# Moving the residual addition into the MoE accumulators from the tensor engine to the vector engine

A Trainium2 kernel in raw Bass, reviewed for correctness before it was run.

## The reference

~~~python
import math
import jax, jax.numpy as jnp
from jax import lax
import numpy as np
D_MODEL = 1024
BATCH = 1
SEQ = 256
DEPTH = 1
ATT_HEADS = 8
ATT_HEAD_DIM = 64
ATT_WIDTH = ATT_HEADS * ATT_HEAD_DIM
MOBA_BLOCK = 256
MOBA_TOPK = 3
MOBA_QBLOCK = 16
ROPE_THETA = 10000.0
HGRN_HEADS = 4
HGRN_KEY_DIM = 128
HGRN_VAL_DIM = 128
HGRN_FDIM = HGRN_HEADS * HGRN_KEY_DIM
HGRN_VDIM = HGRN_HEADS * HGRN_VAL_DIM
HGRN_CHUNK = 64
N_EXPERTS = 32
TOP_K = 4
D_EXPERT = 1024
SWIGLU_LIMIT = 7.0
SWIGLU_ALPHA = 1.702
MOE_BLOCK = 128
RMS_EPS = 1e-6
NEG = -1e30
IN_WIDTHS = [ATT_WIDTH, ATT_WIDTH, ATT_WIDTH,
             HGRN_FDIM, HGRN_FDIM, HGRN_VDIM, HGRN_VDIM,
             D_MODEL, D_MODEL]
D_IN = sum(IN_WIDTHS)
IN_SPLITS = list(np.cumsum(IN_WIDTHS)[:-1].tolist())
kernel_name = 'hybrid_moba_hgrn2_moe_block'
def rmsnorm(x, w):
    xf = x.astype(jnp.float32)
    y = xf * lax.rsqrt(jnp.mean(xf * xf, axis=-1, keepdims=True) + RMS_EPS)
    return (y * w.astype(jnp.float32)).astype(x.dtype)
def apply_rope(t, pos):
    dh = t.shape[-1]
    half = dh // 2
    inv = ROPE_THETA ** (-(jnp.arange(half, dtype=jnp.float32) * 2.0 / dh))
    ang = pos.astype(jnp.float32)[:, None] * inv[None, :]
    cos, sin = jnp.cos(ang), jnp.sin(ang)
    tf = t.astype(jnp.float32)
    t1, t2 = tf[..., :half], tf[..., half:]
    out = jnp.concatenate([t1 * cos - t2 * sin, t2 * cos + t1 * sin], axis=-1)
    return out.astype(t.dtype)
def moba_attention(q, k, v):
    B, H, S, Dh = q.shape
    nb = -(-S // MOBA_BLOCK)
    pad = nb * MOBA_BLOCK - S
    kp = jnp.pad(k, ((0, 0), (0, 0), (0, pad), (0, 0)))
    vp = jnp.pad(v, ((0, 0), (0, 0), (0, pad), (0, 0)))
    kb = kp.reshape(B, H, nb, MOBA_BLOCK, Dh)
    vb = vp.reshape(B, H, nb, MOBA_BLOCK, Dh)
    cnt = jnp.minimum(S - jnp.arange(nb) * MOBA_BLOCK, MOBA_BLOCK).astype(jnp.float32)
    kmean = kb.astype(jnp.float32).sum(axis=3) / cnt[None, None, :, None]
    k_sel = min(MOBA_TOPK, nb)
    scale = Dh ** -0.5
    bi = jnp.arange(B)[:, None, None, None]
    hi = jnp.arange(H)[None, :, None, None]
    def one_qblock(qi):
        q0 = qi * MOBA_QBLOCK
        qblk = lax.dynamic_slice_in_dim(q, q0, MOBA_QBLOCK, axis=2).astype(jnp.float32)
        cur = q0 // MOBA_BLOCK
        qpos = q0 + jnp.arange(MOBA_QBLOCK)
        gate = jnp.einsum('bhqd,bhnd->bhqn', qblk, kmean)
        gate = jnp.where(jnp.arange(nb)[None, None, None, :] < cur, gate, NEG)
        _, sel = lax.top_k(gate, k_sel)
        sel_ok = sel < cur
        ks = kb[bi, hi, sel]
        vs = vb[bi, hi, sel]
        s_sel = jnp.einsum('bhqd,bhqjkd->bhqjk', qblk, ks) * scale
        s_sel = jnp.where(sel_ok[..., None], s_sel, NEG).reshape(B, H, MOBA_QBLOCK, k_sel * MOBA_BLOCK)
        ko = lax.dynamic_slice_in_dim(kp, cur * MOBA_BLOCK, MOBA_BLOCK, axis=2)
        vo = lax.dynamic_slice_in_dim(vp, cur * MOBA_BLOCK, MOBA_BLOCK, axis=2)
        kpos = cur * MOBA_BLOCK + jnp.arange(MOBA_BLOCK)
        s_own = jnp.einsum('bhqd,bhkd->bhqk', qblk, ko) * scale
        s_own = jnp.where(kpos[None, :] <= qpos[:, None], s_own, NEG)
        p = jax.nn.softmax(jnp.concatenate([s_sel, s_own], axis=-1), axis=-1)
        p_sel = p[..., :k_sel * MOBA_BLOCK].reshape(B, H, MOBA_QBLOCK, k_sel, MOBA_BLOCK)
        p_own = p[..., k_sel * MOBA_BLOCK:]
        out = (jnp.einsum('bhqjk,bhqjkd->bhqd', p_sel, vs)
               + jnp.einsum('bhqk,bhkd->bhqd', p_own, vo))
        return out.astype(q.dtype)
    outs = lax.map(one_qblock, jnp.arange(S // MOBA_QBLOCK))
    return outs.transpose(1, 2, 0, 3, 4).reshape(B, H, S, Dh)
def hgrn2(q_in, f_in, i_in, g_in, lb, norm_w):
    B, S, _ = q_in.shape
    H, dk, dv, C = HGRN_HEADS, HGRN_KEY_DIM, HGRN_VAL_DIM, HGRN_CHUNK
    nc = S // C
    qf = jax.nn.silu(q_in.astype(jnp.float32))
    f = lb.astype(jnp.float32) + (1.0 - lb.astype(jnp.float32)) * jax.nn.sigmoid(f_in.astype(jnp.float32))
    logf = jnp.log(f)
    kf = 1.0 - f
    iv = i_in.astype(jnp.float32)
    def to_chunks(t, d):
        return t.reshape(B, nc, C, H, d).transpose(1, 0, 3, 2, 4)
    causal = jnp.tril(jnp.ones((C, C), dtype=bool))
    def step(state, xs):
        qc, kc, ic, lc = xs
        b = jnp.cumsum(lc, axis=2)
        diff = b[:, :, :, None, :] - b[:, :, None, :, :]
        decay = jnp.exp(jnp.where(causal[None, None, :, :, None], diff, -jnp.inf))
        attn = jnp.einsum('bhtd,bhsd,bhtsd->bhts', qc, kc, decay)
        o = (jnp.einsum('bhts,bhsv->bhtv', attn, ic)
             + jnp.einsum('bhtd,bhdv->bhtv', qc * jnp.exp(b), state))
        b_last = b[:, :, -1:, :]
        state = (jnp.exp(b_last[:, :, 0, :])[..., None] * state
                 + jnp.einsum('bhsd,bhsv->bhdv', kc * jnp.exp(b_last - b), ic))
        return state, o
    s0 = jnp.zeros((B, H, dk, dv), jnp.float32)
    _, o = lax.scan(step, s0, (to_chunks(qf, dk), to_chunks(kf, dk), to_chunks(iv, dv), to_chunks(logf, dk)))
    o = o.transpose(1, 0, 3, 2, 4).reshape(B, S, H, dv)
    o = o * lax.rsqrt(jnp.mean(o * o, axis=-1, keepdims=True) + RMS_EPS)
    o = o * norm_w.astype(jnp.float32).reshape(H, dv)
    o = o.reshape(B, S, H * dv) * jax.nn.silu(g_in.astype(jnp.float32))
    return o.astype(q_in.dtype)
def moe_ffn(h, router_w, router_b, w_gate_up, b_gate_up, w_down, b_down):
    B, S, D = h.shape
    T = B * S
    A = T * TOP_K
    hf = h.reshape(T, D)
    logits = (hf @ router_w).astype(jnp.float32) + router_b.astype(jnp.float32)
    top_v, top_e = lax.top_k(logits, TOP_K)
    top_w = jax.nn.softmax(top_v, axis=-1)
    e_flat = top_e.reshape(A)
    w_flat = top_w.reshape(A)
    tok_flat = jnp.repeat(jnp.arange(T, dtype=jnp.int32), TOP_K)
    order = jnp.argsort(e_flat)
    e_sorted = e_flat[order]
    counts = jnp.bincount(e_flat, length=N_EXPERTS)
    start = jnp.cumsum(counts) - counts
    padded = (counts + MOE_BLOCK - 1) // MOE_BLOCK * MOE_BLOCK
    pend = jnp.cumsum(padded)
    pstart = pend - padded
    dest = pstart[e_sorted] + (jnp.arange(A) - start[e_sorted])
    P = A + N_EXPERTS * MOE_BLOCK
    nblk = P // MOE_BLOCK
    row_tok = jnp.zeros((P,), jnp.int32).at[dest].set(tok_flat[order])
    row_w = jnp.zeros((P,), jnp.float32).at[dest].set(w_flat[order])
    blk_e = jnp.minimum(jnp.sum((jnp.arange(nblk) * MOE_BLOCK)[:, None] >= pend[None, :], axis=1), N_EXPERTS - 1)
    xg = hf[row_tok].reshape(nblk, MOE_BLOCK, D)
    def expert_block(args):
        xb, e = args
        gu = xb @ w_gate_up[e] + b_gate_up[e]
        gate = jnp.minimum(gu[:, 0::2], SWIGLU_LIMIT)
        up = jnp.clip(gu[:, 1::2], -SWIGLU_LIMIT, SWIGLU_LIMIT)
        glu = gate * jax.nn.sigmoid(gate * SWIGLU_ALPHA)
        return ((up + 1.0) * glu) @ w_down[e] + b_down[e]
    yg = lax.map(expert_block, (xg, blk_e)).reshape(P, D)
    out = jnp.zeros((T, D), jnp.float32).at[row_tok].add(yg.astype(jnp.float32) * row_w[:, None])
    return out.astype(h.dtype).reshape(B, S, D)
def setup_inputs(seed: int = 0) -> dict:
    key = jax.random.key(seed)
    ks = jax.random.split(key, 16)
    f32 = jnp.float32
    nrm = lambda k, shape, s: jax.random.normal(k, shape, f32) * s
    return {
        'x': jax.random.normal(ks[0], (BATCH, SEQ, D_MODEL), f32),
        'norm1_w': 1.0 + nrm(ks[1], (DEPTH, D_MODEL), 0.02),
        'w_in': nrm(ks[2], (DEPTH, D_MODEL, D_IN), D_MODEL ** -0.5),
        'moba_up': nrm(ks[3], (DEPTH, ATT_WIDTH, D_MODEL), ATT_WIDTH ** -0.5),
        'hgrn_lb_logits': nrm(ks[4], (DEPTH + 1, HGRN_FDIM), 0.1),
        'hgrn_norm_w': 1.0 + nrm(ks[5], (DEPTH, HGRN_VDIM), 0.02),
        'hgrn_up': nrm(ks[6], (DEPTH, HGRN_VDIM, D_MODEL), HGRN_VDIM ** -0.5),
        'w_out': nrm(ks[7], (DEPTH, D_MODEL, D_MODEL), D_MODEL ** -0.5),
        'norm2_w': 1.0 + nrm(ks[8], (DEPTH, D_MODEL), 0.02),
        'router_w': nrm(ks[9], (DEPTH, D_MODEL, N_EXPERTS), D_MODEL ** -0.5),
        'router_b': nrm(ks[10], (DEPTH, N_EXPERTS), 0.01),
        'w_gate_up': nrm(ks[11], (DEPTH, N_EXPERTS, D_MODEL, 2 * D_EXPERT), D_MODEL ** -0.5),
        'b_gate_up': nrm(ks[12], (DEPTH, N_EXPERTS, 2 * D_EXPERT), 0.01),
        'w_down': nrm(ks[13], (DEPTH, N_EXPERTS, D_EXPERT, D_MODEL), D_EXPERT ** -0.5),
        'b_down': nrm(ks[14], (DEPTH, N_EXPERTS, D_MODEL), 0.01),
        'final_norm_w': 1.0 + nrm(ks[15], (D_MODEL,), 0.02),
    }
def reference(x, norm1_w, w_in, moba_up, hgrn_lb_logits, hgrn_norm_w, hgrn_up, w_out,
              norm2_w, router_w, router_b, w_gate_up, b_gate_up, w_down, b_down, final_norm_w):
    B, S, D = x.shape
    pos = jnp.arange(S, dtype=jnp.int32)
    lb_table = jnp.cumsum(jax.nn.softmax(hgrn_lb_logits.astype(jnp.float32), axis=0), axis=0)
    def heads(t):
        return t.reshape(B, S, ATT_HEADS, ATT_HEAD_DIM).transpose(0, 2, 1, 3)
    for l in range(DEPTH):
        h = rmsnorm(x, norm1_w[l])
        proj = h @ w_in[l]
        q_a, k_a, v_a, q_b, f_b, i_b, g_b, gate_a, gate_b = jnp.split(proj, IN_SPLITS, axis=-1)
        q_a = apply_rope(heads(q_a), pos)
        k_a = apply_rope(heads(k_a), pos)
        y_a = moba_attention(q_a, k_a, heads(v_a)).transpose(0, 2, 1, 3).reshape(B, S, ATT_WIDTH)
        y_b = hgrn2(q_b, f_b, i_b, g_b, lb_table[l], hgrn_norm_w[l])
        mixed = (jax.nn.sigmoid(gate_a) * (y_a @ moba_up[l])
                 + jax.nn.sigmoid(gate_b) * (y_b @ hgrn_up[l]))
        x = x + mixed @ w_out[l]
        h2 = rmsnorm(x, norm2_w[l])
        x = x + moe_ffn(h2, router_w[l], router_b[l], w_gate_up[l], b_gate_up[l], w_down[l], b_down[l])
    return rmsnorm(x, final_norm_w)
_drawn_inputs = setup_inputs
def setup_inputs(seed=0):
    import zlib
    import numpy as np
    out = dict(_drawn_inputs(seed))
    spreads = {}
    factors = {'hgrn_lb_logits': 3.13,
     'hgrn_norm_w': 2.697,
     'b_gate_up': 8.0,
     'b_down': 8.0,
     'final_norm_w': 2.867}
    for name, (base, spread) in spreads.items():
        noise = np.random.default_rng([zlib.crc32(name.encode()), seed]).standard_normal(out[name].shape)
        drawn = base * np.exp(spread * noise) if base else spread * noise
        out[name] = __import__('jax').numpy.asarray(drawn.astype(out[name].dtype))
    for name, factor in factors.items():
        out[name] = (out[name] * factor).astype(out[name].dtype)
    return out
~~~

## The kernel before

This version passed the check below.

Parts that the change does not touch are left out, as marked.

~~~python
import concourse.bass as bass
from concourse import mybir
from contextlib import ExitStack
F32 = mybir.dt.float32
F32R = mybir.dt.float32r
I32 = mybir.dt.int32
ALU = mybir.AluOpType
ACT = mybir.ActivationFunctionType
AX = mybir.AxisListType
P = 128
T = 256
TT = T // P
D = 1024
KD = D // P
HEADS, DH = 8, 64
GH, GK = 4, 128
CHUNK = 64
E = 32
TOPK = 4
CAP = 64
ROUNDS = T // CAP
DE = 1024
LIMIT, ALPHA = 7.0, 1.702
EPS = 1e-6
NEG = -1e30
BANKS = 8
SLOTS = 12
PAIRS = E // 2
SCALE = DH ** -0.5
GROUP = 512
RING = 3
QA, KA, VA, QB, FB, IB, GB, GA0, GA1, GB0, GB1 = range(11)
LEVELS = [6, 5, 4, 3, 2, 1, 0]
NMASK = 7
DIAG = 6
LOADS = [FB, QB, QA, KA, VA, IB, GB, GA0, GA1, GB0, GB1, "mu", "hu", "wo0", "wo1"]
GATES = [("g0", GB, 0), ("g1", GB, 1)] + [(f"ga{j}", GA0 + j // 2, j % 2) for j in range(4)] + \
    [(f"gb{j}", GB0 + j // 2, j % 2) for j in range(4)]
PIECES = [(FB, 1, "dve", ("C", 0), None), (QB, 0, "dve", ("C", 1), None), (QB, 1, "dve", ("B", 1), "f0")] + \
# ... lines 40 to 47 left out
AT_PIECE = {(p[0], p[1]): n for n, p in enumerate(PIECES)}
# ... lines 49 to 73 left out
OWN_BANK = {"wo00": 0, "wo10": 1, "wo01": 2, "x1T00": 3, "x1T10": 4, "x1T01": 5, "wo11": 0, "lg0": 1, "lg1": 3, "x1T11": 4,
            "pos0": 5, "pos1": 2, "all": 7, "wT": 6}
OWN_BANK.update({"hu0": 2, "hu1": 3, "mT0": 4, "hu2": 5, "mT1": 2, "hu3": 3, "mT2": 6, "mT3": 7})
UNITS = bank_units()
AT_UNIT = {name: n for n, (name, _) in enumerate(UNITS)}
BANK_OF = [OWN_BANK.get(name, n % BANKS) for n, (name, _) in enumerate(UNITS)]
BANK_USER = {UNITS[n][0]: [UNITS[m][0] for m in range(n) if BANK_OF[m] == BANK_OF[n]][-1:] for n in range(len(UNITS))}
# ... lines 81 to 84 left out
class Steps:
# ... lines 86 to 93 left out
    def settle(self):
        self.eng.wait_ge(*self.last)
def hybrid_block(nc, A, out):
    ctx = ExitStack()
    with ctx:
        def sb(name, shape, dt=F32):
            return ctx.enter_context(nc.sbuf_tensor(name, shape, dt))
        def sem(name):
            return ctx.enter_context(nc.semaphore(name))
        with ExitStack() as early:
            def over(name, pages, dt=F32R):
                return early.enter_context(nc.sbuf_tensor(name, [P, 1024 * pages], dt))[:]
# ... lines 106 to 122 left out
            FRONT = early.enter_context(nc.sbuf_tensor("FRONT", [P, 512], F32))[:]
            MSK = early.enter_context(nc.sbuf_tensor("MSK", [P, 512], I32))[:, 0:NMASK * CHUNK]
            MSK = MSK.rearrange("p (m t) -> p m t", t=CHUNK)
# ... lines 126 to 129 left out
        with ExitStack() as ring:
            ring.enter_context(nc.sbuf_tensor("skip_r", [P, 1024 * (5 + 4 * 6)], F32))
            raw = [ring.enter_context(nc.sbuf_tensor(f"raw{n}", [P, 4096], F32))[:] for n in range(RING)]
        with ExitStack() as later:
            later.enter_context(nc.sbuf_tensor("skip_m0", [P, 1024 * 2], F32))
            bias_parts = later.enter_context(nc.sbuf_tensor("bias_parts", [P, 1024], F32R))[:]
            later.enter_context(nc.sbuf_tensor("skip_m3", [P, 768], F32))
            pick = later.enter_context(nc.sbuf_tensor("pick", [P, 256], F32R))[:].rearrange("p (f g s) -> p f g s", f=2, g=2)
        M = sb("M", [P, 5 * 1024])
        W = sb("W", [P, SLOTS * 4096])
        B = W[:, 10 * 4096:11 * 4096]
        XN = B.rearrange("p (t d) -> p t d", d=D)[:, 0:TT]
        X = sb("X", [P, TT, D])
        CST = sb("CST", [P, 256])
        SMALL = sb("SMALL", [P, 160])
        Z = M[:, 4096:5120]
        EARLY = Z[:, 0:512]
        UCUM_ONES = Z[:, 512:768]
        ROWS, COLS = Z[0:32, 768:896], Z[:, 896:928]
# ... lines 149 to 155 left out
        SF = W[:, 4096:9 * 4096]
# ... lines 157 to 162 left out
        DD = [page(8), page(9)]
        KQ = [page(10), page(11)]
        KX = page(12)
        logf = page(3)
        AT = page(14).rearrange("p (g f t) -> p g f t", g=2 * GH, f=2)
        CT = page(15)[:, 0:512].rearrange("p (h t) -> p h t", h=GH)
# ... lines 169 to 174 left out
        QKT = mpage(0, 2).rearrange("p (a j t) -> p a j t", a=2, j=4)
        qT, kT = QKT[:, 0], QKT[:, 1]
        VI = mpage(2, 2).rearrange("p (a t n) -> p a t n", a=2, t=TT)
        va, ib = VI[:, 0], VI[:, 1]
        HT = mpage(4, 2).rearrange("p (k t) -> p k t", k=KD)
        HT1 = mpage(8, 2).rearrange("p (k t) -> p k t", k=KD)
        SM = mpage(6, 2)[:, 0:1536].rearrange("p (b c) -> p b c", b=4)
# ... lines 182 to 190 left out
        SELT = sb("SELT", [P, T])
        RW = SELT[:].rearrange("p (k e) -> p k e", k=KD)
        RB = EARLY[:, 432:432 + E]
        bias_raw = mpage(7)
        DN_B = mpage(1)[0:E, :]
        FW = X[:, 0, :]
        squares_junk = mpage(7)[:, 512:1024]
        hTe = mpage(0).rearrange("p (k s) -> p k s", k=KD)
        Y = mpage(1)
# ... lines 200 to 202 left out
        OUT = W[:, 2 * 4096:2 * 4096 + 2048].rearrange("p (t d) -> p t d", t=TT)
# ... lines 204 to 214 left out
        def rows_of(tt):
            return X[:, 1 - tt, :]
        def half_rows(tt, half):
            return rows_of(tt)[:, 512 * half:512 * half + 512].rearrange("p (k q) -> p q k", k=4)
        n1w = COLS[:, 0:8]
# ... lines 220 to 234 left out
        CMI = sb("CMI", [1, 1], I32)
# ... lines 236 to 245 left out
        def mixed_chunk_lo(j):
            return mix_lo[j // 2][:, :, P * (j % 2):P * (j % 2) + P]
        def raw_part(what, j, lo=False):
            s, kn = LOADS.index(what) % RING, 4 if what in ("mu", "hu") else KD
            whole = w_lo[s].rearrange("p (k n) -> p k n", k=kn) if lo else (wr4 if kn == 4 else wr8)[s]
            return whole[:, 4 * j:4 * j + 4, :] if what in ("wo0", "wo1") else whole[:, :, 256 * j:256 * j + 256]
        PS = [ctx.enter_context(nc.psum_tensor(f"PS{b}", [P, 512], F32)) for b in range(BANKS)]
        acc = [[PS[2 * t + n] for n in range(2)] for t in range(TT)]
        gu = [PS[4], PS[5]]
        gath, multi = PS[6], PS[7]
# ... lines 256 to 276 left out
        dx_ready, dx_exp, mix_step = sem("dx_ready"), sem("dx_exp"), sem("mix_step")
        round_moved, fin_step = sem("round_moved"), sem("fin_step")
        smax_ready, exp_ready, prob_ready = sem("smax_ready"), sem("exp_ready"), sem("prob_ready")
        osq_ready, rms_ready, sig_ready, yb_ready = (
            sem(n) for n in ("osq_ready", "rms_ready", "sig_ready", "yb_ready"))
        root2_ready, rstd2_ready, xn2_ready = sem("root2_ready"), sem("rstd2_ready"), sem("xn2_ready")
        first_sel_ready, x_regrouped = sem("first_sel_ready"), sem("x_regrouped")
        lgmax_ready, lgexp_ready, mask_ready, wts_ready, rounds_ready = (
            sem(n) for n in ("lgmax_ready", "lgexp_ready", "mask_ready", "wts_ready", "rounds_ready"))
        root3_ready, rstd_ready, out_ready, out_stored, last_y_ready = (
            sem(n) for n in ("root3_ready", "rstd_ready", "out_ready", "out_stored", "last_y_ready"))
        squared, pool_scaled = sem("squared"), sem("pool_scaled")
        ident_loaded = sem("ident_loaded")
        hi_ready, lo_ready = sem("hi_ready"), {"dve": sem("lo_ready_dve"), "pool": sem("lo_ready_pool")}
        hT_hi_ready, hT_lo_ready = sem("hT_hi_ready"), sem("hT_lo_ready")
        mix_hi_ready = sem("mix_hi_ready")
        ya_lo_ready, o_ready, o_hi_ready = sem("ya_lo_ready"), sem("o_ready"), sem("o_hi_ready")
        first_loaded, cst_loaded, router_loaded = sem("first_loaded"), sem("cst_loaded"), sem("router_loaded")
        first_half_used = sem("first_half_used")
        x_free, half_loaded, first_half_loaded = sem("x_free"), sem("half_loaded"), sem("first_half_loaded")
        half_used = {"wo0": sem("half_used_wo0"), "wo1": sem("half_used_wo1")}
        slot_loaded = [sem(f"slot_loaded{m}") for m in range(12)]
        part_loaded = [sem(f"part_loaded{n}") for n in range(3)]
        weights_used = sem("weights_used")
        selw_ready = sem("selw_ready")
        sel_ready, selT_filled, selT_drained = sem("sel_ready"), sem("selT_filled"), sem("selT_drained")
        gath_filled, hTe_ready = sem("gath_filled"), sem("hTe_ready")
        gu_filled, gu_drained = sem("gu_filled"), sem("gu_drained")
        gate_ready, sigm_ready, act_ready = sem("gate_ready"), sem("sigm_ready"), sem("act_ready")
        up_ready = sem("up_ready")
        actT_filled, actT_ready = sem("actT_filled"), sem("actT_ready")
        y_filled, y_ready, moe_done = sem("y_filled"), sem("y_ready"), sem("moe_done")
        def filled(eng, name):
            eng.wait_ge(bank_filled, AT_UNIT[name] + 1)
        def wait_drained(eng, name):
            who, n = drained(name)
            eng.wait_ge(drained_by[who], n)
# ... lines 314 to 326 left out
        def ring(j, m):
            return m
        def by_slots(j, m, first_round):
            return not first_round or j < 2 or j == PAIRS - 1
        def odd_loads(m, first_round, pairs=PAIRS):
            return sum(1 for j in range(pairs) if by_slots(j, m - 1, first_round))
        def unit_src(e, m):
            src = wgu[e + m // 4, m % 4 // 2] if m < 8 else wdn[e + (m - 8) // 2]
# ... lines 335 to 344 left out
        def _(sp):
# ... lines 346 to 352 left out
            for n, what in enumerate(LOADS):
# ... lines 354 to 378 left out
                if n == 1:
# ... lines 380 to 382 left out
                    sp.dma_start(MSK, A["lmask"].rearrange("p (m t) -> p m t", t=CHUNK)).then_inc(lmask_loaded, 16)
            def load_half(m, part, across=False):
                to, src = slots(m), slot_src(0, m)
                if across:
# ... lines 387 to 404 left out
            def used(p, m):
                if m >= 8 and m % 2:
                    sp.wait_ge(y_filled, p * 2 + (m - 8) // 2 + 1)
                elif m % 4 == 3:
                    sp.wait_ge(gu_filled, (p * 2 + m // 4) * 2 + 2)
                else:
                    sp.wait_ge(weights_used, p * 8 + (m - m // 4 if m < 8 else 6 + (m - 8) // 2) + 1)
            def load_pair(p, e, j, first_round, stop=12):
                for m in range(0, stop, 2):
                    if by_slots(j, m, first_round):
                        for n in (m, m + 1):
                            if first_round and j == 1 and n == 0:
                                sp.wait_ge(first_half_used, 1)
                                sp.dma_start(slots(0)[:, 0:2048], slot_src(e, 0)[:, 0:2048]).then_inc(first_half_loaded, 16)
                                used(0, 0)
# ... lines 420 to 423 left out
                    else:
                        for n in (m, m + 1):
                            used(p + (n - SLOTS) // 12, (n - SLOTS) % 12)
                        load_unit(e, j, m)
            last = PAIRS - 1
            for j in range(1, last):
                load_pair(j, 2 * j, j, True)
            load_pair(last, E - 2, last, True, stop=10)
            parts = [(10, 0, 2, slot_loaded[10]), (10, 2, 4, part_loaded[0]),
                     (11, 0, 2, slot_loaded[11]), (11, 2, 3, part_loaded[1]), (11, 3, 4, part_loaded[2])]
            for m, c0, c1, done in parts:
                if c0 == 0:
                    used(last + (m - SLOTS) // 12, (m - SLOTS) % 12)
                sp.dma_start(slots(ring(last, m))[:, 1024 * c0:1024 * c1],
                             slot_src(E - 2, m)[:, 1024 * c0:1024 * c1]).then_inc(done, 16)
            sp.wait_ge(rounds_ready, 1)
            most = sp.value_load(CMI[0:1, 0:1], min_val=0, max_val=T)
            with sp.If(most > CAP):
                with sp.Fori(1, ROUNDS) as r:
                    with sp.If(most > r * CAP):
                        for m in range(12):
                            used(r * PAIRS - 1, m)
                            load(0, 0, m)
                        for j in range(1, PAIRS):
                            load_pair(r * PAIRS + j, 2 * j, j, False)
            sp.wait_ge(x_free, 1)
            sp.dma_start(FW, A["final_norm_w"].unsqueeze(0).to_broadcast([P, D])).then_inc(fw_loaded, 16)
            for (tt, half), ready in (((0, 0), (out_ready, 1)), ((0, 1), (pool_scaled, 1)), ((1, 1), (out_ready, 2))):
                c = slice(512 * half, 512 * half + 512)
                sp.wait_ge(*ready)
                sp.dma_start(out[0, tt * P:(tt + 1) * P, c], OUT[:, tt, c]).then_inc(out_stored, 16)
            sp.wait_ge(out_stored, 16 * 2 * TT)
        @block.gpsimd
        def _(pool):
            st = Steps(pool, pool_step)
            st.did(nc.gpsimd.memset(reset, 1.0))
            st.settle()
            nc.gpsimd.memset(reset.rearrange("p (c t) -> p c t", t=CHUNK)[:, :, 0:1], 0.0).then_inc(pool_ready, 1)
            nc.gpsimd.memset(page(14), 0.0).then_inc(pool_ready, 1)
            pool.wait_ge(cst_loaded, 48)
            for raw, units, done in ((qraw, "qa", q_roped), (kraw, "ka", k_roped)):
                for tt in range(TT):
                    wait_drained(pool, f"{units}{tt}")
                    r4 = raw[:, 512 * tt:512 * tt + 512].rearrange("p (h f c) -> p h f c", h=HEADS, f=2)
                    t1 = rt1[:, 512 * tt:512 * tt + 512].rearrange("p (h f c) -> p h f c", h=HEADS, f=2)
# ... lines 469 to 477 left out
                    nc.gpsimd.tensor_tensor(r4[:, :, 0, :], t1[:, :, 0, :], t2[:, :, 0, :], ALU.subtract)
                    st.did(nc.gpsimd.tensor_tensor(r4[:, :, 1, :], t1[:, :, 1, :], t2[:, :, 1, :], ALU.add), done)
            pool.wait_ge(k_roped, TT)
            pool.wait_ge(at_moved, 1)
# ... lines 482 to 498 left out
        def _(se):
# ... lines 500 to 701 left out
            def drain_y(i, b):
# ... lines 703 to 705 left out
                nc.scalar.copy(Y[rows, 512:1024], multi[64:128, :]).then_inc(y_ready, 1)
            def pair(p, last=False):
                expert(p * 2, 0)
                se.wait_ge(selT_filled, p + 1)
                nc.scalar.copy(selT, gath[:, 0:T]).then_inc(selT_drained, 1)
                expert(p * 2 + 1, 1)
# ... lines 712 to 747 left out
        def _(ve):
# ... lines 749 to 834 left out
            def cross_differences():
                b3, dx = h3(bcum), h3(KX)
                C = CHUNK
                st.did(v.tensor_tensor(dx[:, :, C:2 * C], b3[:, :, 2 * C - 1:2 * C].to_broadcast([P, GH, C]),
                                       b3[:, :, C:2 * C], ALU.subtract), dx_ready)
            def cross_factors():
                kx, kq, k3, q3 = (h3(a) for a in (KX, KQ[0], kf, qs))
                dx = h3(KX)
                C = CHUNK
# ... lines 844 to 969 left out
            def residual(tt, n):
                name = f"wo{tt}{n}"
                filled(ve, name)
                xs = half_rows(tt, n)
                drain(name, v.tensor_tensor(xs, bank(name)[:].rearrange("p (q k) -> p q k", k=4), xs, ALU.add))
            def turned_in():
                filled(ve, "x1T01")
                drain("x1T01", v.tensor_copy(HT[:, 4:8, 0:P], bank("x1T01")[:].rearrange("p (k t) -> p k t", k=4)))
            def highest(tt):
# ... lines 979 to 983 left out
                drain(f"lg{tt}", v.scalar_tensor_tensor(out=lt, in0=bank(f"lg{tt}")[:, 0:E], scalar=rstd[:, tt:tt + 1], in1=RB,
                                                        op0=ALU.mult, op1=ALU.add))
                st.settle()
                st.did(v.max(top8[:, tt, :], lt))
                st.settle()
            def chosen(tt):
# ... lines 990 to 994 left out
                st.did(v.reduce_sum(cgt[:, tt:tt + 1], g, AX.X))
                st.did(v.tensor_tensor_scan(mask[:, tt, :], q, q, 0.0, ALU.add, ALU.bypass))
                st.settle()
                st.did(v.tensor_scalar(need[:, tt:tt + 1], cgt[:, tt:tt + 1], -1.0, float(TOPK), ALU.mult, ALU.add))
                st.settle()
                st.did(v.scalar_tensor_tensor(out=q, in0=mask[:, tt, :], scalar=need[:, tt:tt + 1], in1=q,
                                              op0=ALU.is_le, op1=ALU.mult))
                st.settle()
                st.did(v.tensor_tensor(mask[:, tt, :], g, q, ALU.add), mask_ready)
            def first_places(tt):
                filled(ve, f"pos{tt}")
                st.settle()
                drain(f"pos{tt}", v.scalar_tensor_tensor(out=posm[:, tt, :], in0=bank(f"pos{tt}")[:, 0:E], scalar=1.0,
                                                         in1=mask[:, tt, :], op0=ALU.add, op1=ALU.mult))
                st.settle()
                for f in range(2):
# ... lines 1011 to 1048 left out
            def drain_gathered(p):
                for part, src in enumerate((gath, multi if isinstance(p, int) and p == 0 else gu[0])):
                    ve.wait_ge(gath_filled, p * 2 + part + 1)
                    v.tensor_tensor(hTe[:, 4 * part:4 * part + 4, :], src[:].rearrange("p (k s) -> p k s", k=4),
                                    n2w[:, 4 * part:4 * part + 4].unsqueeze(2).to_broadcast([P, 4, P]),
                                    ALU.mult).then_inc(hTe_ready, 1)
            def activate(i, b, half):
                ve.wait_ge(gu_filled, i * 2 + half + 1)
                g2 = gu[half][:].rearrange("p (n f) -> p n f", f=2)
                v.tensor_scalar(gate[b], g2[:, :, 0], LIMIT, None, ALU.min).then_inc(gate_ready, 1)
                if half:
                    ve.wait_ge(act_ready, i * 2 + 1)
                v.tensor_scalar(up[b], g2[:, :, 1], LIMIT, -LIMIT, ALU.min, ALU.max).then_inc(gu_drained, 1)
                ve.wait_ge(gu_drained, i * 2 + half + 3)
                v.scalar_tensor_tensor(out=up[b], in0=up[b], scalar=1.0, in1=gate[b],
                                       op0=ALU.add, op1=ALU.mult).then_inc(up_ready, 1)
                ve.wait_ge(up_ready, i * 2 + half + 1)
                ve.wait_ge(sigm_ready, i * 2 + half + 1)
                v.tensor_tensor(act[b].rearrange("p (c q) -> p q c", c=8)[:, 32 * half:32 * half + 32, :],
                                up[b].rearrange("p (q c) -> p q c", c=8), sg.rearrange("p (q c) -> p q c", c=8),
                                ALU.mult).then_inc(act_ready, 1)
            def drain_actT(i, b):
                ve.wait_ge(actT_filled, i + 1)
                v.tensor_copy(actT[b], (gu[1] if b else multi)[:].rearrange("p (c s) -> p c s", c=8)).then_inc(actT_ready, 1)
            def pair(p, e, last=False):
                if last:
                    select_weighted(e)
                activate(p * 2, 0, 0)
                if not last:
                    select_weighted(e)
                    select(e + 2)
                activate(p * 2, 0, 1)
                drain_actT(p * 2, 0)
                activate(p * 2 + 1, 1, 0)
                activate(p * 2 + 1, 1, 1)
                drain_actT(p * 2 + 1, 1)
                if not last:
                    bias_selector(e + 2)
                    drain_gathered(p + 1)
            st.did(v.tensor_copy(marks[:, 1:2], eps), gu_drained)
            st.did(v.tensor_copy(marks[:, 2:3], eps), gu_drained)
            drain_gathered(0)
            st.did(bias_selector(0), pick_ready)
            ve.wait_ge(lgexp_ready, TT)
            st.did(v.tensor_tensor(cum, cum, mask, ALU.mult))
            st.settle()
            st.did(v.reduce_sum(wsum, cum, AX.X))
            st.settle()
            st.did(v.reciprocal(wrec, wsum))
            st.settle()
            st.did(v.tensor_tensor(wts, cum, wrec.unsqueeze(2).to_broadcast([P, TT, E]), ALU.mult), wts_ready)
            filled(ve, "all")
            drain("all", v.reduce_max(CM, bank("all")[:, 0:E], AX.X))
            st.settle()
            st.did(v.tensor_copy(CMI[0:1, 0:1], CM[0:1, 0:1]), rounds_ready)
            filled(ve, "wT")
            drain("wT", v.tensor_copy(wT, bank("wT")[0:E, 0:T]))
            st.settle()
            most = ve.value_load(CMI[0:1, 0:1], min_val=0, max_val=T)
            with ve.Fori(0, E // 2 - 1) as p:
                pair(p, p * 2)
            pair(E // 2 - 1, E - 2, last=True)
            ve.wait_ge(y_filled, E)
            v.tensor_copy(Y[64:128, 512:1024], gu[0][64:128, :]).then_inc(last_y_ready, 1)
            with ve.If(most > CAP):
                with ve.Fori(1, ROUNDS) as r:
                    with ve.If(most > r * CAP):
                        v.tensor_scalar(posm, posm, -float(CAP), None, ALU.add).then_inc(round_moved, 1)
                        bias_selector(0)
                        ve.wait_ge(round_moved, r)
                        select(0)
                        drain_gathered(r * (E // 2))
                        with ve.Fori(0, E // 2 - 1) as p:
                            pair(r * (E // 2) + p, p * 2)
                        pair(r * (E // 2) + (E // 2 - 1), E - 2, last=True)
            f = Steps(ve, fin_step)
            def weigh(tt, n):
                ve.wait_ge(squared, 2 * tt + n + 1)
                c = slice(512 * n, 512 * n + 512)
                f.did(v.tensor_tensor(OUT[:, tt, c], acc[tt][n][:], FW[:, c], ALU.mult))
            def inverse_root(tt):
                ve.wait_ge(root3_ready, tt + 1)
# ... lines 1131 to 1138 left out
            inverse_root(1)
            f.did(v.scalar_tensor_tensor(out=OUT[:, 1, 512:1024], in0=acc[1][1][:], scalar=rstd[:, 1:2], in1=FW[:, 512:1024],
                                         op0=ALU.mult, op1=ALU.mult), out_ready)
        @block.tensor
        def _(pe):
# ... lines 1144 to 1163 left out
            def transposed(name, tt, j):
                ps = begin(name)
                for a in range(4):
                    k = 4 * j + a
                    ins = tr(ps[:, P * a:P * a + P], XN[:, tt, P * k:P * k + P], ident)
                end(ins)
            pe.wait_ge(ident_loaded, 16)
            pe.wait_ge(small_loaded, 48)
            end(tr(begin("rows")[:, 0:20], ROWS[0:20, :], ident[0:20, 0:20]))
            for tt in range(TT):
                pe.wait_ge(xn_ready, tt + 1)
# ... lines 1175 to 1188 left out
            def split_T(name, what, j):
# ... lines 1190 to 1193 left out
                for a in range(2):
                    for w, x in ((w_h, hT_hi), (w_l, hT_hi), (w_h, hT_lo)):
                        if a == 0 and w is w_l:
                            wait_lo(what, j)
                        if a == 0 and x is hT_lo:
                            pe.wait_ge(hT_lo_ready, 1)
                        for k in range(KD):
                            ins = mm(ps[:, T * a:T * a + T], w[:, k, P * a:P * a + P], x[:, k, :],
                                     start=(k == 0 and w is w_h and x is hT_hi), stop=(k == KD - 1 and x is hT_lo))
                end(ins)
            def split(name, what, tt, hi=hT_hi, lo=hT_lo, lo_there=(hT_lo_ready, 1), kn=KD, half=0):
                ps = begin(name)
                last = AT_PIECE[what, 2 * half + 1]
                s, (buf, _) = LOADS.index(what) % RING, PIECES[last][3]
                w_h = {"A": hi_a, "B": hi_b, "C": hi_c, "D": hi_d}[buf[-1]].rearrange("p (j k n) -> p k j n", n=256, k=kn)
                w_l = w_lo[s].rearrange("p (k n) -> p k n", k=kn)[:, :, 512 * half:512 * half + 512]
                rows = slice(P * tt, P * tt + P)
                pe.wait_ge(hi_ready, last + 1)
                for k in range(kn):
                    mm(ps[:].rearrange("p (j n) -> p j n", j=2), hi[:, k, rows], w_h[:, k, 2 * half:2 * half + 2],
                       start=(k == 0), stop=False)
                wait_lo(what, 2 * half + 1)
                for k in range(kn):
                    mm(ps[:], hi[:, k, rows], w_l[:, k], start=False, stop=False)
                pe.wait_ge(*lo_there)
                for k in range(kn):
                    ins = mm(ps[:].rearrange("p (j n) -> p j n", j=2), lo[:, k, rows], w_h[:, k, 2 * half:2 * half + 2],
                             start=False, stop=(k == kn - 1))
                end(ins)
            split_T("f1", FB, 1)
            for j in range(2):
                split_T(f"q{j}", QB, j)
            def level(name):
# ... lines 1227 to 1237 left out
                C = CHUNK
# ... lines 1239 to 1477 left out
            def totals():
# ... lines 1479 to 1484 left out
                for tt in range(TT):
                    ins = tr(ps[0:E, P * tt:P * tt + P], wts[:, tt, 0:E], ident)
                end(ins, "wT")
            def combine(tiles=range(TT)):
                for tt in tiles:
                    for n in range(2):
                        ins = mm(acc[tt][n][:], selT[:, P * tt:P * tt + P], Y[:, 512 * n:512 * n + 512],
                                 start=False, stop=True, skip_group_check=True)
                return ins
            def arrived(at, m):
                r, j = at
                slot = ring(j, m)
                if isinstance(r, int) and isinstance(j, int) and j == 0 and m in (3, 4, 5, 6, 10, 11):
                    pe.wait_ge(half_loaded, 6 * 16)
                if not isinstance(j, int) and m == 0:
                    pe.wait_ge(first_half_loaded, 16)
                if m % 2 == 0:
                    pe.wait_ge(slot_loaded[m], 16 * (j + 1) if isinstance(r, int) else r * (16 * PAIRS) + 16 * (j + 1))
                elif not isinstance(j, int):
                    pe.wait_ge(slot_loaded[m], 32)
# ... lines 1505 to 1507 left out
                else:
                    pe.wait_ge(slot_loaded[m], r * (16 * PAIRS) + 16 * (odd_loads(m, True) - PAIRS + j + 1))
                return slot
            def gate_up(at, i, m, b, opening, between=None):
# ... lines 1512 to 1518 left out
                for s in range(4):
                    if opening and m == 0 and s == 2:
                        pe.wait_ge(hTe_ready, 2)
                    slot = arrived(at, m + s)
                    if s < 3:
                        for kk in range(2):
                            for half in range(2):
                                if s == 0 and kk == 0:
                                    pe.wait_ge(gu_drained, i * 2 + half + 1)
                                ins = one(half, 2 * s + kk, slot, kk)
                            if opening and m == 0 and s == 0 and kk == 0:
                                ins.then_inc(first_half_used, 1)
                        ins.then_inc(weights_used, 1)
                        if s == 2:
# ... lines 1533 to 1535 left out
                            for half in range(2):
                                mm(gu[half][:], pick[:, b].rearrange("p g s -> p (g s)"),
                                   bias_parts[:, 512 * half:512 * half + 512], start=False, stop=False,
                                   skip_group_check=True)
                            if opening and m == 0:
                                totals()
                    else:
# ... lines 1543 to 1548 left out
            def act_T(i, b):
# ... lines 1550 to 1554 left out
                if not isinstance(i, int):
                    tr((gu[1] if b else multi)[:, 0:P], act[b][:, 0:P], ident)
                for c in range(8):
                    for g in range(2):
                        rows, cols = slice(64 * g, 64 * g + 64), slice(64 * c, 64 * c + 64)
                        ins = mm((gu[1] if b else multi)[rows, cols], act[b][rows, cols], ident[rows, rows],
                                 start=True, stop=True)
                ins.then_inc(actT_filled, 1)
            def down(at, i, m, b, between=False, final=False):
                pe.wait_ge(actT_ready, i + 1)
                if b and not final:
                    pe.wait_ge(y_ready, i + 1)
                dst = gu[0] if final else multi
                for kh in range(2):
                    slot = arrived(at, m + kh)
                    for k in range(4):
                        if final and k >= 2 and (kh, k) != (0, 3):
                            pe.wait_ge(part_loaded[kh * (k - 1)], 16)
                        for n in range(2):
                            ins = mm(dst[64 * n:64 * n + 64, :], actT[b][:, 4 * kh + k, :],
                                     dn_slot[slot][:, k, 512 * n:512 * n + 512],
                                     start=(kh == 0 and k == 0), stop=(kh == 1 and k == 3))
                    ins.then_inc(y_filled if kh else weights_used, 1)
                    if between and kh == 0:
                        act_T(i + 1, 1)
            def start_acc(n):
                if n == 0:
                    wait_drained(pe, "wT")
                    pe.wait_ge(moe_small_loaded, 16)
                tt, half = n // 2, n % 2
                mm(acc[tt][half][:], wT[:, P * tt:P * tt + P], DN_B[:, 512 * half:512 * half + 512],
                   start=True, stop=True, skip_group_check=True)
            def add_residual():
                for tt in range(TT):
                    for n in range(2):
                        mm(acc[tt][n][:].rearrange("p (q k) -> p q k", k=4), ident, half_rows(tt, n), start=False, stop=True,
                           skip_group_check=True)
            def pair(r, j, last=False, final=False, only=False):
                at, p, first = (r, j), j if isinstance(r, int) else r * PAIRS + j, isinstance(j, int) and j == 0
                i = p * 2
                opening = first and isinstance(r, int)
                pe.wait_ge(hTe_ready, 1 if opening else p * 2 + 2)
                def former_sums(s):
                    if s == 1:
                        pe.wait_ge(y_ready, i + 1)
                        combine([0])
                gate_up(at, i, 0, 0, opening, between=former_sums if final else None)
                def selector_T():
                    pe.wait_ge(selw_ready, p + 1)
                    for tt in range(TT):
                        ins = tr(gath[:, P * tt:P * tt + P], selw[:, tt, :], ident)
                    ins.then_inc(selT_filled, 1)
                def first_sums(s):
                    start_acc(s)
                    if s == 0:
# ... lines 1610 to 1612 left out
                if opening:
                    gate_up(at, i + 1, 4, 1, False, between=first_sums)
                else:
                    pe.wait_ge(y_ready, i + 1)
                    ins = combine([1] if final else range(TT))
                    if only:
                        ins.then_inc(x_free, 1)
                    selector_T()
                    act_T(i, 0)
                    gate_up(at, i + 1, 4, 1, False)
                down(at, i, 8, 0, between=final)
                if not final:
                    act_T(i + 1, 1)
                pe.wait_ge(selT_drained, p + 1)
                if not last:
                    gather(p + 1)
                down(at, i + 1, 10, 1, final=final)
            def other_pairs(only):
                add_residual()
                with pe.Fori(1, PAIRS - 1) as j:
                    pair(0, j)
                pair(0, PAIRS - 1, last=True, final=True, only=only)
            def final_sums():
                for tt in range(TT):
                    for n in range(2):
                        if (tt, n) == (0, 1):
                            pe.wait_ge(last_y_ready, 1)
                        mm(acc[tt][n][:], selT[:, P * tt:P * tt + P], Y[:, 512 * n:512 * n + 512],
                           start=False, stop=True, skip_group_check=True).then_inc(moe_done, 1)
            pair(0, 0)
            pe.wait_ge(rounds_ready, 1)
            most = pe.value_load(CMI[0:1, 0:1], min_val=0, max_val=T)
            with pe.If(most < CAP + 1):
                other_pairs(True)
                pe.wait_ge(y_ready, E + 1)
                final_sums()
            with pe.Else():
                other_pairs(False)
                pe.wait_ge(y_ready, E + 1)
                pe.wait_ge(last_y_ready, 1)
                with pe.Fori(1, ROUNDS) as r:
                    with pe.If(most > r * CAP):
                        pe.wait_ge(gu_drained, r * (2 * E) + 2)
                        gather(r * PAIRS)
                        for j in range(PAIRS):
                            pair(r, j, last=(j == PAIRS - 1))
                        pe.wait_ge(y_ready, (r + 1) * E + 1)
                mm(gath[:, 0:CAP], ident, ident[:, 0:CAP], start=True, stop=True).then_inc(x_free, 1)
                final_sums()
_INS = ['x', 'norm1_w', 'w_in', 'moba_up', 'hgrn_lb_logits', 'hgrn_norm_w', 'hgrn_up', 'w_out', 'norm2_w', 'router_w',
# ... lines 1663 to 1687 left out
def kernel(**inputs):
# ... lines 1689 to 1691 left out
    from concourse.bass_utils import run_bass_kernel_spmd as _run
    nc = _bacc.Bacc("TRN2", target_bir_lowering=False, num_devices=1, dynamic_dma_scratch_size=1024)
    cst, lmask = shape_constants()
    arrays, args = {}, {}
    for name, a in [(n, _np.ascontiguousarray(inputs[n])) for n in _INS] + [("cst", cst), ("lmask", lmask)]:
        arrays[f"in_{name}_dram"] = a
        args[name] = nc.dram_tensor(f"in_{name}_dram", a.shape, _mybir.dt.from_np(a.dtype), kind="ExternalInput").ap()
    out = nc.dram_tensor("out_0_dram", (1, T, D), F32, kind="ExternalOutput").ap()
# ... lines 1700 to 1703 left out
~~~

## The change

The residual rows in `X` must be added to the four PSUM accumulators `acc` before the final norm. This version takes that work off the tensor engine, which did it with identity matmuls after pair 0. The vector engine now does it with four in-place `tensor_tensor` adds during the last pair of the first round, when the accumulators are idle. A new semaphore `residual_added` orders those adds before the final sums and before `final_norm_w` is loaded over half of `X`.

~~~diff
--- before.py
+++ after.py
@@ -291,9 +291,9 @@
         hT_hi_ready, hT_lo_ready = sem("hT_hi_ready"), sem("hT_lo_ready")
         mix_hi_ready = sem("mix_hi_ready")
         ya_lo_ready, o_ready, o_hi_ready = sem("ya_lo_ready"), sem("o_ready"), sem("o_hi_ready")
         first_loaded, cst_loaded, router_loaded = sem("first_loaded"), sem("cst_loaded"), sem("router_loaded")
-        first_half_used = sem("first_half_used")
+        first_half_used, residual_added = sem("first_half_used"), sem("residual_added")
         x_free, half_loaded, first_half_loaded = sem("x_free"), sem("half_loaded"), sem("first_half_loaded")
         half_used = {"wo0": sem("half_used_wo0"), "wo1": sem("half_used_wo1")}
         slot_loaded = [sem(f"slot_loaded{m}") for m in range(12)]
         part_loaded = [sem(f"part_loaded{n}") for n in range(3)]
@@ -446,8 +446,9 @@
                             load(0, 0, m)
                         for j in range(1, PAIRS):
                             load_pair(r * PAIRS + j, 2 * j, j, False)
             sp.wait_ge(x_free, 1)
+            sp.wait_ge(residual_added, 1)
             sp.dma_start(FW, A["final_norm_w"].unsqueeze(0).to_broadcast([P, D])).then_inc(fw_loaded, 16)
             for (tt, half), ready in (((0, 0), (out_ready, 1)), ((0, 1), (pool_scaled, 1)), ((1, 1), (out_ready, 2))):
                 c = slice(512 * half, 512 * half + 512)
                 sp.wait_ge(*ready)
@@ -1069,17 +1070,26 @@
                                 ALU.mult).then_inc(act_ready, 1)
             def drain_actT(i, b):
                 ve.wait_ge(actT_filled, i + 1)
                 v.tensor_copy(actT[b], (gu[1] if b else multi)[:].rearrange("p (c s) -> p c s", c=8)).then_inc(actT_ready, 1)
-            def pair(p, e, last=False):
+            def add_residual():
+                ve.wait_ge(selT_filled, PAIRS)
+                for tt in range(TT):
+                    for n in range(2):
+                        sums = acc[tt][n][:].rearrange("p (q k) -> p q k", k=4)
+                        ins = v.tensor_tensor(sums, sums, half_rows(tt, n), ALU.add)
+                ins.then_inc(residual_added, 1)
+            def pair(p, e, last=False, first_round=False):
                 if last:
                     select_weighted(e)
                 activate(p * 2, 0, 0)
                 if not last:
                     select_weighted(e)
                     select(e + 2)
                 activate(p * 2, 0, 1)
                 drain_actT(p * 2, 0)
+                if last and first_round:
+                    add_residual()
                 activate(p * 2 + 1, 1, 0)
                 activate(p * 2 + 1, 1, 1)
                 drain_actT(p * 2 + 1, 1)
                 if not last:
@@ -1106,9 +1116,9 @@
             st.settle()
             most = ve.value_load(CMI[0:1, 0:1], min_val=0, max_val=T)
             with ve.Fori(0, E // 2 - 1) as p:
                 pair(p, p * 2)
-            pair(E // 2 - 1, E - 2, last=True)
+            pair(E // 2 - 1, E - 2, last=True, first_round=True)
             ve.wait_ge(y_filled, E)
             v.tensor_copy(Y[64:128, 512:1024], gu[0][64:128, :]).then_inc(last_y_ready, 1)
             with ve.If(most > CAP):
                 with ve.Fori(1, ROUNDS) as r:
@@ -1583,13 +1593,8 @@
                     pe.wait_ge(moe_small_loaded, 16)
                 tt, half = n // 2, n % 2
                 mm(acc[tt][half][:], wT[:, P * tt:P * tt + P], DN_B[:, 512 * half:512 * half + 512],
                    start=True, stop=True, skip_group_check=True)
-            def add_residual():
-                for tt in range(TT):
-                    for n in range(2):
-                        mm(acc[tt][n][:].rearrange("p (q k) -> p q k", k=4), ident, half_rows(tt, n), start=False, stop=True,
-                           skip_group_check=True)
             def pair(r, j, last=False, final=False, only=False):
                 at, p, first = (r, j), j if isinstance(r, int) else r * PAIRS + j, isinstance(j, int) and j == 0
                 i = p * 2
                 opening = first and isinstance(r, int)
@@ -1627,12 +1632,12 @@
                 if not last:
                     gather(p + 1)
                 down(at, i + 1, 10, 1, final=final)
             def other_pairs(only):
-                add_residual()
                 with pe.Fori(1, PAIRS - 1) as j:
                     pair(0, j)
                 pair(0, PAIRS - 1, last=True, final=True, only=only)
+                pe.wait_ge(residual_added, 1)
             def final_sums():
                 for tt in range(TT):
                     for n in range(2):
                         if (tt, n) == (0, 1):
~~~

## The check

The check is the build for the chip, then a run in the instruction-level simulator with its race detector on. The run must end, and the outputs must be finite and agree with the reference within bounds. The ways it can end:

A. it passes
B. a data race: two accesses to the same memory (SBUF, PSUM or DRAM) that nothing orders, a PSUM bank conflict among them
C. a semaphore race: a wait that different increments can meet, or an increment or clear that is not ordered with a wait and can change what the wait sees
D. deadlock or hang: instructions wait on each other for ever, whether the build finds the cycle, the simulator stops, or the run times out
E. NaN or inf turns up in an output or on the way
F. wrong values: finite, but they differ from the reference by more than the check allows
G. a read of memory that was never written or still holds another tile's data, or an access out of bounds
H. the build refuses the kernel: no space, an operand or instruction that the hardware rules do not allow, or a check of the builder such as low-precision accumulation
I. the chip stops the program with an error

## The review, before the run

**PSUM banks 0–3 (`acc`), the riskiest place.** The tensor engine and the vector engine now both write them.
- Before the adds: in the final pair the tensor engine runs `combine([0])` inside `former_sums`, then `combine([1])`, then `selector_T()`. The last transpose of `selector_T()` raises `selT_filled`.
- Matmuls complete in program order, so `ve.wait_ge(selT_filled, PAIRS)` covers both combines. Pair p raises the count to p+1, so 16 is reached only by pair 15 of the first round.
- After the adds: the tensor engine's remaining work in that pair goes to `multi` (7) and `gu` (4, 5). It next touches `acc` in `final_sums`, or in round 1's `combine`. Both come after `pe.wait_ge(residual_added, 1)` at the end of `other_pairs`, and both branches call `other_pairs`.
- No other engine is seen to touch `acc` before `moe_done`, so there is no bank conflict.

**Written-bits.** The Trainium skill's PSUM page says vector writes neither set nor clear them.
- `start_acc` uses `start=True` over all 512 columns and 128 partitions of each bank. Every later combine uses `start=False`, and nothing else issues a starting matmul in banks 0–3.
- The bits are therefore set when `final_sums` runs, and it adds to what the vector engine wrote. The seed is not lost.
- The accumulating calls carry `stop=True, skip_group_check=True`, so no group is open when the vector engine reads.

**`X`.**
- The values come from the vector engine's own `residual`. Its drains are followed by tensor-engine transposes and by vector waits such as `filled(ve, "x1T01")` and the router logits, so the read in the last pair is long ordered.
- `X` lies after `M` and `W`. The visible overlays `raw` (pages 29–40), `bias_parts` and `pick` end well before page 53.
- The only late writer is the `FW` load over `X[:, 0, :]`, which is `rows_of(1)`. It now waits on both `x_free` and `residual_added`. Keeping `x_free` still orders it after the earlier tensor-engine readers.
- The increment sits on the last of four adds. The vector queue is strict FIFO, so it covers the earlier three. Gpsimd code that already passed relies on the same thing: the `r4` subtract carries no increment and the following add does.

**Deadlock.**
- The vector engine reaches `add_residual` after `drain_actT(p * 2, 0)`, which waits for `actT_filled` 31. `act_T(i, 0)` follows `selector_T()` on the tensor engine, so `selT_filled` is already 16.
- `selector_T()` needs `selw_ready`, which comes from `select_weighted(e)` at the head of the last pair.
- The tensor engine may then wait in `down` or `act_T(i + 1, 1)` for later activations. The adds depend on none of those.
- The sync engine waits for `residual_added` only after all its weight loads are issued, those of later rounds included.

**Counts.** `residual_added` has one increment and waits of 1. Only the static last pair passes `first_round=True`; the later-round call leaves it False, so the residual is added once. `selT_filled` has one incrementing engine and now two waiting engines, with monotonic thresholds.

**Operands.**
- `sums` is `p (q k) -> p q k`, shape [128, 128, 4]. `half_rows` has the same shape and logical order, the pairing already used in `residual`.
- There is one PSUM input and one SBUF input, both at partition 0, and the output is fp32. In-place elementwise use has precedent in `cum`.
- No in-place hazard exists between the four adds, since each has its own bank.

**Numerics.** The residual is added in fp32, later in the sum; only rounding order changes. The router path is untouched.

**Build.** The tensor engine's `add_residual` and its one call are both gone. The vector version uses names from the enclosing scope. One more semaphore is needed.

The place that deserves the least trust is accumulation by matmul onto data the vector engine wrote in PSUM. It holds because all bits were set by `start_acc` and the combines.

Chances: A 91%, B 3%, C 1%, D 1%, E 0.5%, F 2%, G 0.5%, H 1%, I 0%.

Forecast: A

## The result

The version passed the check.

## An earlier try

An earlier version of this change failed with a data race:

~~~text
RaceCondition: Single-core race (core 0)
READ(X) without proper synchronization with prior op WRITE(X) that updates fw_loaded to 16, but this READ only waited on fw_loaded >= 0. The prior op is SDMA packets on HWDGE queue of SP (qSPDynamicHW) engines 0,1,2,3,4,5,6,7,8,9,10,11,12,13,14,15 (#151 on engine 0).
Prior Instruction I-1364 :  SP DMACopy wait:S[x_free]>=1 out=[dt.float32@X_set:[[2048, 128], [1, 1024]]] in=[dt.float32@in_final_norm_w_dram_set:[[0, 128], [1, 1024]]] queue=qSPDynamicHW mode=Copy oob_is_err=True cce_op=AluOpType.bypass single_packet=False ant_dge_precooked=True  update:S[fw_loaded]+=16
Current Instruction I-2531 : DVE TensorTensor out=[dt.float32@PS2_set:[[512, 128], [1, 512]]] in=[dt.float32@PS2_set:[[512, 128], [1, 512]], dt.float32@X_set:[[2048, 128], [1, 128], [128, 4]]] op=AluOpType.add 
~~~

From that version to this one:

~~~diff
--- before.py
+++ after.py
@@ -441,18 +441,19 @@
             with sp.If(most > CAP):
                 with sp.Fori(1, ROUNDS) as r:
                     with sp.If(most > r * CAP):
                         for m in range(12):
                             used(r * PAIRS - 1, m)
                             load(0, 0, m)
                         for j in range(1, PAIRS):
                             load_pair(r * PAIRS + j, 2 * j, j, False)
             sp.wait_ge(x_free, 1)
+            sp.wait_ge(residual_added, 1)
             sp.dma_start(FW, A["final_norm_w"].unsqueeze(0).to_broadcast([P, D])).then_inc(fw_loaded, 16)
             for (tt, half), ready in (((0, 0), (out_ready, 1)), ((0, 1), (pool_scaled, 1)), ((1, 1), (out_ready, 2))):
                 c = slice(512 * half, 512 * half + 512)
                 sp.wait_ge(*ready)
                 sp.dma_start(out[0, tt * P:(tt + 1) * P, c], OUT[:, tt, c]).then_inc(out_stored, 16)
             sp.wait_ge(out_stored, 16 * 2 * TT)
         @block.gpsimd
         def _(pool):
             st = Steps(pool, pool_step)
~~~

## Which parts matter

Each of these was run through the same check:

- the change without its part at lines 1587 to 1591 (from `def add_residual():`) of the kernel before: passed the check

## Why

The change turns on three shared resources: the `X` row that `FW` overwrites, the four `acc` banks, and the written-bits of those banks. The earlier try decides the first. The other two rest on the code and on the pass.

**`FW` over `X`.** `FW` is `X[:, 0, :]`, and `rows_of(1)` is the same row. Before the change, the tensor engine's `add_residual()` ran at the head of `other_pairs`, ahead of the combine that raises `x_free` in the same queue. So `x_free` also meant that the residual had been read.

After the change the reader is the vector engine, and it waits for `ve.wait_ge(selT_filled, PAIRS)`. In the final pair, with `only=True`, the tensor engine raises `x_free` on `combine([1])`, and only then runs `selector_T()`, which raises `selT_filled`. So `x_free` is raised before the adds may even begin.

The earlier try had every part of this version except `sp.wait_ge(residual_added, 1)`, and it failed there. Its message pairs the DMA with `wait:S[x_free]>=1` against a DVE add with `out=[dt.float32@PS2_set`. `PS2` is `acc[1][0]`, the third of the four adds and the first to read `X[:, 0, :]`; the two before it read `X[:, 1, :]`. The new wait closes the gap. In the other branch `x_free` comes from the later `mm(gath[:, 0:CAP], ...)`, after `pe.wait_ge(residual_added, 1)`, so there `x_free` alone would cover the adds.

**Banks 0 to 3.**
- Before the adds, the wait for `selT_filled` at 16 puts both combines of the final pair ahead of them, since matmuls complete in order. This wait looks backed up too: `drain_actT(p * 2, 0)`, ahead of the adds in the vector queue, waits for `actT_filled` 31, and `act_T(i, 0)` raises that after `selector_T()`. Taken alone, a wait for `selT_filled` at 15 would be met by the pair before and would not order the adds after those combines (not run).
- After the adds, the tensor engine's remaining work in that pair goes, in the printed lines, to `multi` and `gu`. `pe.wait_ge(residual_added, 1)` then stands before `final_sums` and before the later rounds.
- That wait looks backed up by another path. `down(at, i + 1, 10, 1, final=final)` waits for an `actT_ready` count that the vector engine raises after the adds in its own queue. Whether the version would pass without the explicit wait was not run.

**Written-bits.** The vector engine's write must be added to by the later matmuls. The Trainium skill's PSUM page says that vector and scalar writes leave the bits alone and that a matmul without the first flag adds where the bit is set. `start_acc` starts all four full banks with `start=True`. The combines and `final_sums` use `start=False`, so the final sums add to the residual. A `start=True` in `final_sums` would have thrown away the partial sum (not run).

**Once only.** The static last pair alone passes `first_round=True`. If the later-round call passed it too, the residual would be added again in any round that ran (not run).

**The part left out.** The run without lines 1587 to 1591 keeps the tensor engine's definition of `add_residual`. Its call is removed by another hunk, so the kept definition is dead code. That pass says nothing about ordering.

**Not settled.** The later-round path may not have been exercised. No run isolates the `selT_filled` threshold or the tensor engine's wait.

## On a chip

The pass leaves open whether the tensor and vector engines ever meet on banks 0 to 3 on a chip, where the Trainium skill's PSUM page says a collision is not arbitrated, can corrupt data and ends the run with an error. The semaphore waits in the code keep them apart, but no chip run is shown.

## The review in hindsight

The forecast was right. The steps that bear on it were tracing `selT_filled` to 16 behind both combines, and noting of the `FW` load that "It now waits on both `x_free` and `residual_added`".

That second point was left short. The review did not work out that `x_free` is raised before `selector_T()`, so that the new wait carries the whole ordering in the single-round branch. The lines in `pair` show this: `ins.then_inc(x_free, 1)` stands directly above `selector_T()`. The earlier try failed at that place, while the review gave least trust to the written-bits.

One support was weak: the claim that an increment on the last of four vector adds covers the earlier three was backed by a gpsimd precedent, which is another engine. The vector engine's strict FIFO queue, which the review also named, is the argument that bears on it, and the passing run did not contradict it.

## What to carry to other kernels

When a read moves from one engine to another, list every semaphore that used to stand for "this buffer is free" and check whether the new reader is still ordered to finish before its increment. Here `x_free` covered the old reader because its read stood ahead of the increment in one queue, and the earlier try raced once the reader moved. When a vector write lands in a PSUM accumulator between matmuls, also check that an earlier matmul has set the written-bits of every element, that no later one starts afresh (and no transpose of 1- or 2-byte elements writes) in the same bank and 32-partition quadrants before the sum is read, and that semaphores order the engines' accesses to that bank in those quadrants.
